# A change to a kernel

A Trainium2 kernel in raw Bass. Each change is traced through the code before it is run; then its result is given, and at the end why.

## The inputs

From the reference program:

~~~python
D_MODEL = 1024
BATCH = 1
SEQ = 512
DEPTH = 2
PLE_DIM = 256
ROPE_THETA = 500000.0
MAX_POS_OFFSET = 4096
A_HEAD_DIM = 64
A_HEADS = D_MODEL // (2 * A_HEAD_DIM)
A_ROT = A_HEAD_DIM // 4
A_PATTERNS = ((128, 1), (512, 4), (2048, 16))
B_HEADS = D_MODEL // 128
B_Q_LORA = 3 * D_MODEL // 8
B_KV_LORA = D_MODEL // 4
B_NOPE = 64
B_ROPE = 32
B_V = 64
C_HEAD_DIM = 64
C_HEADS = D_MODEL // (2 * C_HEAD_DIM)
C_ROT = C_HEAD_DIM // 4
D_FF = 256 * math.ceil(8 * D_MODEL / 3 / 256)
CONV_WIDTH = 3
Q_BLOCK = 128
LN_EPS = 1e-5
RMS_EPS = 1e-6
NEG_INF = -1e30
N_AB = (DEPTH + 1) // 2
N_C = DEPTH // 2
ALPHA = (2 * DEPTH) ** 0.25
BETA = (8 * DEPTH) ** -0.25
A_WIDTH = A_HEADS * A_HEAD_DIM
AB_IN = 3 * A_WIDTH + B_Q_LORA + B_KV_LORA + B_ROPE
AB_MIX = A_WIDTH + B_HEADS * B_V
C_QK = C_HEADS * 2 * C_HEAD_DIM
C_MIX = C_HEADS * 2 * C_HEAD_DIM
N_BRANCH = 4
BRANCH_WIDTH = D_MODEL // N_BRANCH
HEAD_DIM = 64
NSA_HEADS = BRANCH_WIDTH // HEAD_DIM
NSA_CMP_LEN = 32
def setup_inputs(seed=0):
    out = dict(first_inputs(seed))
    for name, value in second_inputs(seed + 1).items():
        if name != "x":
            out[name + "_2"] = value
    return out
def setup_inputs(seed=0):
    import zlib
    import numpy as np
    out = dict(_drawn_inputs(seed))
    spreads = {}
    factors = {'ab_q_norm': 8.0,
     'ab_kv_norm': 8.0,
     'c_subln': 8.0,
     'ffn_conv_b': 7.645,
     'cmp_pos_2': 5.358,
     'cmp_b1_2': 21.996,
     'cmp_b2_2': 8.0}
    for name, (base, spread) in spreads.items():
        noise = np.random.default_rng([zlib.crc32(name.encode()), seed]).standard_normal(out[name].shape)
        drawn = base * np.exp(spread * noise) if base else spread * noise
        out[name] = __import__('jax').numpy.asarray(drawn.astype(out[name].dtype))
    for name, factor in factors.items():
        out[name] = (out[name] * factor).astype(out[name].dtype)
    return out
~~~

## The kernel

This version passes the check below. Parts that the changes do not touch are left out, as marked.

~~~python
import math
from contextlib import ExitStack
import numpy as np
import concourse.bass as bass
from concourse import mybir
F32 = mybir.dt.float32
F32R = mybir.dt.float32r
BF16 = mybir.dt.bfloat16
I32 = mybir.dt.int32
ALU = mybir.AluOpType
ACT = mybir.ActivationFunctionType
AX_X = mybir.AxisListType.X
P = 128
S = 512
D = 1024
KD = D // P
ST = S // P
DEPTH = 2
HD = 64
A_HEADS = 8
B_HEADS, B_NOPE, B_ROPE, B_QK = 8, 64, 32, 96
# ... lines 22 to 29 left out
ROPE_THETA, MASK = 500000.0, -1e30
# ... lines 31 to 105 left out
        kind, at = key[0], key[1:]
# ... lines 107 to 132 left out
        elif kind in ("gate", "up"):
# ... lines 134 to 217 left out
def table_pack():
# ... lines 219 to 240 left out
    log_count = np.where(count > 0, np.log(np.maximum(count, 1)), MASK).astype(np.float32)
# ... lines 242 to 296 left out
UNITS = attention_units()
# ... lines 298 to 327 left out
def build(nc, dram, out):
    ctx = ExitStack()
    with ctx:
        def sb(name, shape, dt=F32):
            return ctx.enter_context(nc.sbuf_tensor(name, shape, dt))
        def sem(name):
            return ctx.enter_context(nc.semaphore(name))
        REGION = 134
        ring = sb("ring", [P, RING, BLK])
        w_parts = [sb("w_hi", [P, RING, BLK], F32R), sb("w_lo", [P, RING, BLK], F32R)]
# ... lines 338 to 348 left out
        work = sb("work", [P, 6, S])
        prob, rope_tmp = work[:, 0:4, :], work[:, 4:6, :]
# ... lines 351 to 358 left out
        rownorm = sb("rownorm", [P, 8])
# ... lines 360 to 367 left out
        banks = ctx.enter_context(nc.psum_tensor("bank", [P, 8, S], F32))
        psum = [banks[:, i, :] for i in range(8)]
# ... lines 370 to 395 left out
        ident, ones = tab("ident", P), tab("ones", P)
# ... lines 397 to 413 left out
        v_ab = place(80, ST, A_HEADS * HD)
        k_b = place(92, 8, S)
        q_rope = place(124, 2, S)
        log_count = place(108, ST, S)
# ... lines 418 to 461 left out
        conv_x, conv_b = prob[:, 0:2, :], rstd
# ... lines 463 to 475 left out
        split_hi, split_ready = sem("split_hi"), sem("split_ready")
# ... lines 477 to 479 left out
        later_in, late_in, unit_set = sem("later_in"), sem("late_in"), sem("unit_set")
        half_done, block_done = sem("half_done"), sem("block_done")
# ... lines 482 to 485 left out
        v_stored = sem("v_stored")
        rope_raw, rope_split, rope_perm, roped = sem("rope_raw"), sem("rope_split"), sem("rope_perm"), sem("roped")
        rope_freed, rope_sined = sem("rope_freed"), sem("rope_sined")
        lat_raw, qb_stored, kb_stored = sem("lat_raw"), sem("qb_stored"), sem("kb_stored")
        squared, summed, std_ready, normed = sem("squared"), sem("summed"), sem("std_ready"), sem("normed")
        scored, maxed, exped, scaled = sem("scored"), sem("maxed"), sem("exped"), sem("scaled")
        c_summed, c_upper_ready = sem("c_summed"), sem("c_upper_ready")
        second_upper, second_split = sem("second_upper"), sem("second_split")
        turned, pt_stored, weighed, attended = sem("turned"), sem("pt_stored"), sem("weighed"), sem("attended")
# ... lines 495 to 501 left out
        conv_mid, conv_done, gelu_done, hid_ready = (sem("conv_mid"), sem("conv_done"), sem("gelu_done"),
                                                     sem("hid_ready"))
        conv_mid2 = sem("conv_mid2")
# ... lines 505 to 510 stand in the diff
        stored, prepared, spread = sem("stored"), sem("prepared"), sem("spread")
        compress_step, cleared, gated = sem("compress_step"), sem("cleared"), sem("gated")
        sig_ready, merged, merge_link, x_next = sem("sig_ready"), sem("merged"), sem("merge_link"), sem("x_next")
        out_stored = sem("out_stored")
        T = {}
        T["v"] = Tally([("A", i) for i in range(4)] + [("B", i) for i in range(4)] + [("C", i) for i in range(8)])
# ... lines 517 to 558 left out
        T["second"] = Tally([(key, layer) for layer in range(DEPTH) for key in SECOND_UPPER])
# ... lines 560 to 568 left out
        first_c = TURN_AT[("C", 0), 0]
        def blend_slot(t, c):
            return work[:, 2 * ((t - first_c) % 3) + c, :]
        def scaled_bank(i, n):
# ... lines 573 to 578 stand in the diff
            return tile.rearrange("p (b r) -> p b r", r=32)[:, :, 0]
        block = ctx.enter_context(nc.Block())
        def done(key):
            return AT[key] + 1
# ... lines 583 to 585 left out
        def _(sp):
            for s in range(RING):
                sp.dma_start(ring[:, s, :], dram["weights"][s]).then_inc(full[s], 16)
            lo = TABS["log_count"]
# ... lines 590 to 606 left out
        def _(pe):
            def half_of(n, h):
                pe.wait_ge(split_ready, 2 * n + (h + 1))
            def arrived(key, h=0):
                half_of(AT[key], h)
                return both(w_parts, np.s_[:, AT[key] % RING, :])
            def passes(bank, lhs, rhs, start, stop):
                pe.matmul(bank, lhs[0], rhs[0], start=start, stop=False, skip_group_check=True)
                pe.matmul(bank, lhs[0], rhs[1], start=False, stop=False, skip_group_check=True)
                return pe.matmul(bank, lhs[1], rhs[0], start=False, stop=stop, skip_group_check=True)
            def cols_of(pair, lo, n):
                return pair[0][:, lo:lo + n], pair[1][:, lo:lo + n]
            def project(key, bank, rhs, ready=None, halfway=None):
                w = arrived(key)
                for k in range(KD):
                    if k == KD // 2:
                        mm.then_inc(half_done, 1)
# ... lines 624 to 630 left out
            def moved(k):
                return both(moving, np.s_[:, k, :])
            def project_half(key, bank, rhs, h):
# ... lines 634 to 636 left out
                mm.then_inc((half_done, block_done)[h], 1)
            def project_pair(first, two_banks, ready):
# ... lines 639 to 641 left out
                for k in range(KD):
# ... lines 643 to 646 left out
                    for h in range(2):
                        mm = passes(two_banks[h], cols_of(w[h], k * P, P), moved(k), k == 0, k == KD - 1)
                        if k == KD - 3:
                            mm.then_inc(half_done, 1)
                        if k == KD - 1:
                            mm.then_inc(block_done, 1)
            def project_third(key, bank, part):
                w = arrived(key)
                for j in range(8 * part, 8 * part + 8):
                    k, p = divmod(j, 3)
                    if j == 12:
                        mm.then_inc(half_done, 1)
                        arrived(key, 1)
                    mm = pe.matmul(bank, cols_of(w, k * P, P)[p == 2], moved(k)[p == 1], start=(j == 0), stop=(j == 23),
# ... lines 661 to 680 left out
            def tokens_values(keys, lhs, banks, width, per, ready=None):
                for i, key in enumerate(keys):
                    w = arrived(key)
                    if ready:
                        pe.wait_ge(parts_ready, T["parts"][ready + (i * per + per - 1,)])
                    for j in range(per):
                        if j == per // 2:
                            mm.then_inc(half_done, 1)
                            arrived(key, 1)
                        for st in range(ST):
                            k = i * per + j
                            mm = passes(banks[st], cols_of(lhs(k), st * P, P), cols_of(w, j * width, width), k == 0,
                                        k == len(keys) * per - 1)
                    mm.then_inc(block_done, 1)
# ... lines 695 to 701 stand in the diff
                    for a, b in ((0, 0), (0, 1), (1, 0)):
                        for c in range(2):
                            q_part, k_part = in_parts(u, i)[c]
                            mm = pe.matmul(at[c], q_part[a][:, i * P:i * P + P], k_part[b][:, 0:w], start=(a + b == 0),
# ... lines 706 to 714 left out
            def heads_in_pairs(units, q, k, v, extra, causal=False, seed=None, between=None, last_rope=None,
                               second=None, opened=None, in_parts=None):
                turns = [(u, i) for u in units for i in range(ST)]
                halves = [(u, h) for u in units for h in range(2)]
                def values(u, h, tiles):
                    g = GROUP_AT[u]
                    opens = not seed or u[0] == "fox"
                    last = 2 * h + 1 if causal else ST - 1
                    for t in tiles:
                        if t == 0:
                            pe.wait_ge(pt_stored, TURN_AT[(u, 2 * h + 1)] + 1)
                            if h == 0 and seed and u[0] != "win":
                                pe.wait_ge(attended, g)
                                if u[0] == "slc":
                                    seed(u)
                            elif h == 0 and not seed and g >= 2:
                                pe.wait_ge(attended, g - 1)
                        lo = max(t * P - 2 * P * h, 0) if causal else 0
                        for c in range(2):
                            mm = pe.matmul(out_bank(u)[HD * c:HD * c + HD, 2 * P * h + lo:2 * P * h + 2 * P], v(u, t, c),
                                           pt_half[:, h, c, t, lo:2 * P], start=(opens and h == 0 and t == 0),
                                           stop=(t == last), skip_group_check=True)
                    if h == 1 and tiles[-1] == last and u[0] != "slc":
                        mm.then_inc(weighed, 1)
# ... lines 739 to 741 left out
                for u, i in turns[:AHEAD]:
                    if second and i == 1:
                        second()
# ... lines 745 to 752 left out
                for n, (u, i) in enumerate(turns):
# ... lines 754 to 756 left out
                    if t >= 1:
                        pe.wait_ge(pt_stored, t)
                    for c in range(2):
# ... lines 760 to 766 stand in the diff
                    if n >= 2:
                        u, h = halves[n // 2 - 1]
                        values(u, h, tiles_of(h, n % 2))
                u, h = halves[-1]
                values(u, h, [*tiles_of(h, 0), *tiles_of(h, 1)])
            def heads_blended(units, q, k, v, rhs, in_parts):
                turns = [(u, i) for u in units for i in range(ST)]
                def values(u, t):
                    g = GROUP_AT[u]
                    if t == 0:
                        pe.wait_ge(pt_stored, TURN_AT[(u, ST - 1)] + 1)
                        pe.wait_ge(attended, g - 1)
                    mm = pe.matmul(psum[6 + g % 2], v(u, t), pt[:, g % 2, t, :], start=(t == 0), stop=(t == ST - 1),
                                   skip_group_check=True)
                    if t == ST - 1:
                        mm.then_inc(weighed, 1)
# ... lines 783 to 789 left out
                for n, (u, i) in enumerate(turns):
# ... lines 791 to 795 left out
                    for kt in range(ST):
                        mm = pe.transpose(psum[4 + t % 2][:, kt * P:kt * P + P], blend_slot(t, 0)[:, kt * P:kt * P + P], ident)
                    mm.then_inc(turned, 1)
# ... lines 799 to 804 left out
                    if n >= ST:
                        values(turns[n - ST][0], i)
                for i in range(ST):
                    values(units[-1], i)
# ... lines 809 to 842 left out
            def feed_forward(i):
# ... lines 844 to 849 left out
                def gate_and_up(it, par):
                    pe.wait_ge(hid_ready, 2 * it + (par + 1 + KF * layer))
                    for half in range(2):
# ... lines 853 to 855 left out
                        for k in range(KD):
                            if k == KD // 2:
                                mm.then_inc(half_done, 1)
# ... lines 859 to 866 left out
                for h in range(2):
                    banks = psum[4:8] if h == 0 else psum[0:4]
                    d0 = AT[("down", layer, h, 0)]
                    def down(b, it, first=False, last=False):
# ... lines 871 to 874 left out
                        for j in range(2):
                            if j:
                                mm.then_inc(half_done, 1)
# ... lines 878 to 892 left out
            def project_first_p(layer):
                pe.wait_ge(parts_ready, T["parts"][("p", layer)])
                half_of(AT[("pleproj", layer, 0)], 1)
                for n, bank in enumerate(FIRST_P_BANK):
                    for k in range(2):
                        mm = passes(psum[bank][:], cols_of(first_p_parts, k * S + n * P, P), both(p_parts, np.s_[:, k, :]),
                                    k == 0, k == 1)
                        if (n, k) == (2, 0):
                            mm.then_inc(half_done, 1)
# ... lines 902 to 904 left out
            def project_p(layer, half):
                key = ("pleproj", layer, half)
                w = arrived(key)
                for k in range(2):
                    if k:
                        mm.then_inc(half_done, 1)
# ... lines 911 to 927 left out
            def mixer_a():
                tokens_values([("vA", i) for i in range(4)], moved, [psum[i][:] for i in range(4)], S, 2, ready=("x", 0))
                pe.wait_ge(inputs_in, 16 * N_INPUTS)
                for n in range(5):
                    if n < 4:
                        pe.wait_ge(v_stored, T["v"][("A", n)])
# ... lines 934 to 938 left out
                for k in range(KD):
                    if k == 5:
                        arrived(("kpe", 0), 1)
                    mm = passes(psum[1][0:B_QK, :], cols_of(w, k * B_QK, B_QK), moved(k), k == 0, k == KD - 1)
                    if k == 5:
                        mm.then_inc(half_done, 1)
                mm.then_inc(block_done, 1)
                for t in range(7):
# ... lines 947 to 954 left out
                    project(("qkA", t), psum[t % 4][:], moved, halfway=turn_last)
# ... lines 956 to 958 left out
            def mixer_b():
                pe.wait_ge(parts_ready, T["parts"][("lat", 4)])
                for i in range(3):
                    w = arrived(("qup", i))
                    for c in range(2):
                        n = 2 * i + c
                        if n >= 4:
                            pe.wait_ge(attended, GROUP_AT[("A", n - 2)] + 1)
                        for k in range(3):
                            if 3 * c + k == 4:
                                mm.then_inc(half_done, 1)
                                arrived(("qup", i), 1)
                            mm = passes(psum[n if n < 4 else n + 2][:], cols_of(w, (3 * c + k) * P, P), moved(k), k == 0, k == 2)
# ... lines 972 to 974 left out
                w = arrived(("kvk", 0))
                for j in range(4):
                    if j == 2:
                        mm.then_inc(half_done, 1)
                        arrived(("kvk", 0), 1)
# ... lines 980 to 983 left out
                    for k in range(2):
                        lo = j * 2 * P + k * P
                        mm = passes(psum[j][:], cols_of(w, lo, P), moved(3 + k), k == 0, k == 1)
# ... lines 987 to 1000 stand in the diff
                    return qk_a[half(c), u[1], :] if u[0] == "A" else q_b[0:B_QK, 2 * u[1] + c, :]
                def k(u, c):
                    return qk_a[half(c), 4 + u[1], :] if u[0] == "A" else k_b[0:B_QK, 2 * u[1] + c, :]
                def v(u, t, c):
                    lo = HD * (2 * u[1] + c)
                    return v_ab[:, t, lo:lo + HD]
                def opened():
# ... lines 1008 to 1013 stand in the diff
                        project_half(("qkA", 7), psum[7][:], moved, 1)
                    elif n == 3:
                        turn_pairs(("qkA", 7), perm_a, P, late_bank=psum[7])
                    elif n == 5:
# ... lines 1018 to 1024 stand in the diff
                    pe.wait_ge(x_ple, KD if half else KD - 2)
                    tokens_values([("vC", 4 * half + i) for i in range(4)], moved_c,
                                  [psum[4 * (1 - half) + i][:] for i in range(4)], S, 2, ready=("x", 1))
                for t in range(15):
                    if t < 4:
                        pe.wait_ge(v_stored, T["v"][("C", t + 2 if t < 2 else t + 4)])
                    else:
                        pe.wait_ge(rope_freed, ROPE_AT[("qkC", t - 4)] + 1)
                    if t == 4:
                        pe.wait_ge(v_stored, T["v"][("C", 5)])
                    project(("qkC", t), psum[C_BANK[t]][:], moved_c,
                            halfway=(lambda: turn_pairs(("qkC", t - 1), perm_a, P)) if t else None)
            def heads_c():
# ... lines 1038 to 1043 left out
                heads_blended([u for u in UNITS if u[0] == "C"], lambda u, c: qk_c[half(c), u[1], :],
# ... lines 1045 to 1052 left out
                for n in range(C_HEADS):
# ... lines 1054 to 1057 left out
                    pe.matmul(psum[4 + n % 4][:], ident[:, row:row + 1].broadcast_to([P, P]), rstd[:, g, :], start=True,
# ... lines 1059 to 1066 left out
            def compress(layer, i):
# ... lines 1068 to 1070 left out
                for l in range(8):
                    if l == 4:
                        mm.then_inc(half_done, 1)
# ... lines 1074 to 1110 left out
            def project_second(layer):
# ... lines 1112 to 1139 left out
                pe.wait_ge(second_split, T["second"][("fq0", layer)])
                project(("fk", layer, 1), psum[2][:], rhs)
                compress(layer, 3)
                pe.wait_ge(second_split, T["second"][("fq1", layer)])
# ... lines 1144 to 1151 left out
                pe.wait_ge(second_split, T["second"][("fk0", layer)])
# ... lines 1153 to 1156 left out
                pe.wait_ge(second_split, T["second"][("fk1", layer)])
# ... lines 1158 to 1169 left out
            def heads_second(layer):
# ... lines 1171 to 1199 left out
                heads_in_pairs([u for u in UNITS if len(u) == 3 and u[1] == layer], None, None, v, extra, in_parts=parts_second, causal=True, seed=seed,
                               between=gate_third, second=conv_read, opened=pools_read)
            def merge(layer):
                n0 = AT[("merge", layer, 0, 0)]
                per = N_BRANCH + 1
                with pe.Fori(0, KD // 4) as it:
                    for d in range(4):
                        for i in range(N_BRANCH):
# ... lines 1208 to 1211 left out
                            for k in range(KD):
                                if k == KD // 2:
                                    mm.then_inc(half_done, 1)
# ... lines 1215 to 1222 left out
                        for i in range(N_BRANCH):
                            if i == 2:
                                mm.then_inc(half_done, 1)
# ... lines 1226 to 1231 left out
                def out_part(n, tiles):
                    key = ("out2", layer, n)
                    w = arrived(key)
                    for k in tiles:
                        if k == KD // 2:
                            mm.then_inc(half_done, 1)
# ... lines 1238 to 1266 left out
        def _(act):
# ... lines 1268 to 1272 left out
            def raw(job, dst, src, scale=1.0, bias=None):
                if bias is None:
                    ins = act.activation(dst, src, ACT.Copy, scale=scale)
                else:
                    ins = act.activation(dst, src, ACT.Identity, bias=bias, scale=scale)
                ins.then_inc(rope_raw, 1)
            def raw_upper(job, src, scale=1.0, late=False):
# ... lines 1280 to 1283 left out
                act.activation(hi, src, ACT.Copy, scale=scale).then_inc(rope_raw, 1)
            def upper(key, dst, src):
                act.activation(dst, src, ACT.Copy).then_inc(hi_ready, 1)
            def values(keys, blk, dst, src):
                act.wait_ge(block_done, done(blk))
                for i, _ in enumerate(keys):
                    act.activation(dst(i), src(i), ACT.Copy).then_inc(v_stored, 1)
            def deviation(key, bank, count, eps, buf):
                act.wait_ge(summed, T["summed"][key])
                act.activation(std[:, buf, :], bank[:], ACT.Sqrt, bias=eps, scale=1.0 / count).then_inc(std_ready, 1)
            def attention(units, causal=False, masked=False, between=None):
                turns = [(u, i) for u in units for i in range(ST)]
                def copy_turned(u, i):
                    t = TURN_AT[(u, i)]
                    act.wait_ge(turned, t + 1)
                    kt, lo = i + 1 if causal else ST, i % 2 * P
                    act.activation(pt_half[:, i // 2, :, 0:kt, lo:lo + P],
                                   banks[:, 4:6, 0:kt * P].rearrange("p c (k q) -> p c k q", k=kt),
                                   ACT.Copy).then_inc(pt_stored, 1)
                for n, (u, i) in enumerate(turns):
                    t = TURN_AT[(u, i)]
# ... lines 1305 to 1313 stand in the diff
                        between(n)
                    if n:
                        copy_turned(*turns[n - 1])
                copy_turned(*turns[-1])
                if between:
                    between(len(turns) + 1)
            def attention_c(units):
                turns = [(u, i) for u in units for i in range(ST)]
                def copy_turned(u, i):
                    t, g = TURN_AT[(u, i)], GROUP_AT[u]
                    act.wait_ge(turned, t + 1)
                    if i == 0:
                        act.wait_ge(weighed, g - 1)
                    act.activation(pt[:, g % 2, :, i * P:i * P + P], psum[4 + t % 2].rearrange("p (k q) -> p k q", k=ST),
                                   ACT.Copy).then_inc(pt_stored, 1)
                def finish(u):
                    g = GROUP_AT[u]
                    act.wait_ge(weighed, g + 1)
                    act.activation(mix[:, u[1], :], psum[6 + g % 2], ACT.Copy).then_inc(attended, 1)
                    act.activation(square[:, u[1], :], psum[6 + g % 2], ACT.Square).then_inc(squared, 1)
                act.activation(table_in[:, 0:1], col("eps_ln"), ACT.Exp)
                for n, (u, i) in enumerate(turns):
                    t = TURN_AT[(u, i)]
                    act.wait_ge(turned, max(t - 2, first_c))
                    if n == 3:
                        act.wait_ge(block_done, done(("qkC", 15)))
                    if n >= 3:
                        copy_turned(*turns[n - 3])
                    for c in range(2):
                        act.wait_ge(maxed, 2 * t + c + 1)
                        at = 2 * (t % 4) + c
                        act.activation(blend_slot(t, c), psum[2 * (t % 2) + c], ACT.Exp, bias=negmax[:, at:at + 1],
                                       accum_out=rowsum[:, at:at + 1]).then_inc(exped, 1)
# ... lines 1347 to 1358 left out
            def setup():
# ... lines 1360 to 1365 left out
                lo = TABS["log_count"]
                act.dma_start(log_count, dram["tables"][:, lo:lo + ST * S].rearrange("p (q k) -> p q k", q=ST)).then_inc(
# ... lines 1368 to 1373 left out
                values(range(4), ("vA", 3), lambda i: v_ab[:, i, :], lambda i: psum[i])
# ... lines 1375 to 1377 left out
                act.activation(angle[:, :, :], rest[:, :, :], ACT.Sin, scale=0.5).then_inc(setup_act, 1)
                act.wait_ge(setup_dve, SETUP["lam_sums"])
                act.activation(neg_lam[:, 2:4], neg_lam[:, 0:2], ACT.Exp).then_inc(setup_act, 1)
            def mixer_a():
                act.wait_ge(constants_bf, 3)
                for n in range(5):
                    act.wait_ge(block_done, done(("lat", n)))
                    act.activation(lat[:, n, :], psum[n % 4][:], ACT.Copy).then_inc(lat_raw, 1)
                    act.wait_ge(lat_raw, n + 1)
                    act.activation(lat_square[:, n, :], lat[:, n, :], ACT.Square).then_inc(squared, 1)
                act.wait_ge(block_done, done(("kpe", 0)))
                raw_upper(("kpe",), psum[1][0:B_QK, :])
                for t in range(7):
                    act.wait_ge(block_done, done(("qkA", t)))
# ... lines 1392 to 1395 left out
            def mixer_b():
                act.wait_ge(block_done, done(("qup", 0)))
                for r in range(2):
                    raw_upper(("qB", r), psum[r][:], B_QK ** -0.5)
                for h in range(B_HEADS):
                    act.wait_ge(block_done, done(("qup", 1 + h // 4)))
                    bank = psum[2 + h // 2 if h < 4 else 4 + h // 2]
                    act.activation(q_b[0:B_NOPE, h, :], bank[HD * (h % 2):HD * (h % 2) + HD, :], ACT.Copy,
                                   scale=B_QK ** -0.5).then_inc(qb_stored, 1)
                act.wait_ge(block_done, done(("kvk", 0)))
# ... lines 1406 to 1412 stand in the diff
                    act.wait_ge(normed, T["normed"][("C", n)])
                    upper(("mix", layer, n), moving[0][:, n, :], mix[:, n, :])
            def scaled_ahead(i):
                tiles = z_ffn if i % 2 else z
                act.wait_ge(block_done, done(("down", i // 2, 0, 0) if i % 2 else ("mixout", i // 2, 0)))
                if i % 2:
                    act.wait_ge(x_joined, i // 2 + 1)
                for n in range(direct(i), KD):
                    act.activation(tiles[:, n, :], x[:, n, :], ACT.Copy, scale=ALPHA).then_inc(prescaled, 1)
            def keep_first_p(layer, n):
                if n < 3:
                    act.wait_ge(p_projected, 3 * layer + n + 1)
                else:
                    act.wait_ge(block_done, done(("pleproj", layer, 0)))
                act.activation(first_p[n], psum[FIRST_P_BANK[n]][:], ACT.Copy).then_inc(p_kept, 1)
            def norm_squares(i):
# ... lines 1429 to 1450 left out
                act.activation(drift, psum[5][:], ACT.Copy, scale=1.0 / D).then_inc(drift_ready, 1)
# ... lines 1452 to 1465 left out
            def feed_forward(i):
                layer = i // 2
                n0 = AT[("gate", layer, 0)]
                with act.Fori(0, KF // 2) as it:
                    for par in range(2):
# ... lines 1471 to 1473 left out
                        act.activation(conv_t[:, par, :], psum[par][:], ACT.Identity,
                                       scale=cols[:, bass.ds(2 * it + w1, 1)],
# ... lines 1476 to 1479 left out
                        act.activation(hid[0][:, 2 * it + par, :], gelu_t[:, par, :], ACT.Copy).then_inc(hid_hi, 1)
            def per_layer(layer):
                for n in range(KD):
                    act.wait_ge(block_done, done(("plegate", layer, n)))
# ... lines 1484 to 1499 left out
            def heads_ab(kind):
                if kind == "A":
                    act.activation(table_in[:, 0:1], col("eps_ln"), ACT.Exp)
                def last_keys(n):
# ... lines 1504 to 1510 stand in the diff
                    for st in range(ST):
                        act.activation(v_c[:, st, S * half:S * half + S], psum[4 * (1 - half) + st][:],
                                       ACT.Copy).then_inc(v_stored, 1)
                for t in range(15):
                    if t and c_in_parts(t - 1) is not None:
                        act.wait_ge(c_summed, c_in_parts(t - 1) + 1)
                        act.activation(c_upper[:, t - 1, :], psum[4 + ROPE_AT[("qkC", t - 1)] % 2][:],
                                       ACT.Copy).then_inc(c_upper_ready, 1)
                    act.wait_ge(block_done, done(("qkC", t)))
                    raw_upper(("qkC", t), psum[C_BANK[t]][:], HD ** -0.5 if t < 8 else 1.0)
            def heads_c():
                attention_c([u for u in UNITS if u[0] == "C"])
# ... lines 1523 to 1525 left out
            def gain(i, n):
# ... lines 1527 to 1530 left out
                if i < DEPTH:
                    act.activation(gained[0][:, n, :], x[:, n, :], ACT.Copy,
                                   scale=col("norm2_g", KD * i + n)).then_inc(hi_ready, 1)
# ... lines 1534 to 1541 left out
            def store(dst, src, func=ACT.Copy, **more):
                act.activation(dst, src, func, **more).then_inc(stored, 1)
            def project_second(layer):
                at = lambda key: act.wait_ge(block_done, done(key))
                def upper_second(key, src, scale=1.0):
                    if key[0] != "f":
                        act.wait_ge(roped, ROPE_AT[(key, layer)] + 1)
                    act.activation(second_parts[key][0][:, :], src, ACT.Copy, scale=scale).then_inc(second_upper, 1)
# ... lines 1550 to 1606 left out
                for g in range(4):
                    act.wait_ge(spread, 6 * layer + g + 3)
                    rows = slice(HD * (g % 2), HD * (g % 2) + HD)
                    store(mix[rows, 2 + g // 2, :], psum[4 + g][rows, :],
                          scale=col("pool_scale", 2 * layer + g // 2, rows))
            def upper_w1(layer, i):
                n = AT[("w1", layer, i)]
                act.wait_ge(full[n % RING], 16 * (n // RING) + 16)
                for h, spent in enumerate((half_done, block_done)):
                    at = slice(h * BLK // 2, (h + 1) * BLK // 2)
                    act.wait_ge(spent, n - RING + 1)
                    act.activation(w_parts[0][:, n % RING, at], ring[:, n % RING, at], ACT.Copy).then_inc(w1_upper, 1)
            def heads_second(layer):
                def gate_raw(n):
                    if n >= 4 and n % 3 == 1:
                        t = n // 3 - 1
                        act.wait_ge(block_done, done(("sgate", layer, t)))
# ... lines 1624 to 1653 left out
        def _(dve):
# ... lines 1655 to 1695 left out
            def normalize(key, tiles, gains, buf, behind=None, first=None, bank=None):
                dve.wait_ge(std_ready, T["std"][key])
                inverse(rstd[:, buf, :], std[:, buf, :], slice(0, P))
                by = rstd[:, buf, :] if bank is None else bank
                if first:
                    first()
                for n, (dst, src) in enumerate(tiles):
                    if bank is not None and n >= 3:
                        dve.wait_ge(parts_ready, T["parts"][("h2", key[1], n - 3)])
                    dve.scalar_tensor_tensor(out=dst, in0=src, scalar=gains(n), in1=by, op0=ALU.mult,
# ... lines 1706 to 1710 left out
            def attention(units, evacuate, causal=False, masked=False, gate=None, first=()):
                turns = [(u, i) for u in units for i in range(ST)]
                def normalised(u, i):
                    t = TURN_AT[(u, i)]
                    at = 2 * (t % 4)
                    w = (i + 1) * P if causal else S
# ... lines 1717 to 1723 stand in the diff
                    g = GROUP_AT[u]
                    dve.wait_ge(weighed, g + 1)
                    dve.tensor_copy(evacuate(u), out_bank(u)).then_inc(attended, 1)
                pending = [step if type(step) is tuple else (0, step) for step in first]
                for n, (u, i) in enumerate(turns):
                    t = TURN_AT[(u, i)]
                    w = (i + 1) * P if causal else S
# ... lines 1731 to 1741 stand in the diff
                                          negate=True).then_inc(maxed, 2)
                    if n:
                        normalised(*turns[n - 1])
                    before = units[max(n // ST - 1, 0)]
                    if i == 3 and n > ST and before[0] != "slc":
                        finish(before)
                    elif pending and pending[0][0] <= n:
                        pending.pop(0)[1]()
                normalised(*turns[-1])
                finish(units[-1])
                for _, step in pending:
                    step()
            def setup():
# ... lines 1755 to 1792 left out
                dve.tensor_copy(ident_bf[:], ident).then_inc(constants_bf, 1)
# ... lines 1794 to 1812 left out
            def latent_norms():
                steps = []
                for j, (name, lo, hi) in enumerate((("q_norm", 0, 3), ("kv_norm", 3, 5))):
# ... lines 1816 to 1819 left out
                    for n in range(lo, hi):
                        def scale(n=n, j=j, gain=col(name, n - lo)):
# ... lines 1822 to 1828 left out
            def mixed_steps():
                def split(n):
                    dve.wait_ge(block_done, done(("kvv", 0)))
                    dve.wait_ge(attended, GROUP_AT[("A" if n < 4 else "B", n % 4)] + 1)
                    split_here(("mix", 0, n), n, mix[:, n, :])
                return [(0 if n < 4 else ST * (n - 3) + 4, lambda n=n: split(n)) for n in range(KD)]
            def latent_steps():
# ... lines 1836 to 1838 left out
                for n in range(5):
                    def split(n=n):
                        if n == 0:
                            dve.wait_ge(block_done, done(("qkA", 7)))
# ... lines 1843 to 1855 left out
            def heads_ab(kind):
                if kind == "A":
                    dve.wait_ge(later_in, 16 * N_LATER)
                attention([u for u in UNITS if u[0] == kind], lambda u: mix[:, (0 if u[0] == "A" else 4) + u[1], :],
                          masked=kind == "A", first=latent_steps() if kind == "A" else mixed_steps())
# ... lines 1861 to 1876 left out
            def residual(i):
                layer = i // 2
                tiles = z_ffn if i % 2 else z
                def bank_of(n):
                    if i % 2 == 0:
                        dve.wait_ge(block_done, done(("mixout", layer, n)))
                        return psum[n % 4][:]
                    if n < 4:
                        dve.wait_ge(block_done, done(("down", layer, 0, KF // 2 - 1)))
# ... lines 1886 to 1888 left out
                    else:
                        dve.wait_ge(block_done, done(("down", layer, 1, KF // 2 - 1)))
# ... lines 1891 to 1932 left out
            def norm(i):
# ... lines 1934 to 1958 left out
                by = rstd[:, 0, :] if i % 2 else psum[7][:]
                link(dve.transpose(by, inverse_tmp[:, :].unsqueeze(2).broadcast_to([P, S // 32, 32])))
                dve.wait_ge(centered, sum(CENTRED[:i]) + ahead)
                for n in range(KD):
# ... lines 1963 to 1967 left out
                    dve.scalar_tensor_tensor(out=scaled_bank(i, n), in0=t[:, n, :], scalar=col(gain, KD * (i // 2) + n),
                                             in1=by, op0=ALU.mult, op1=ALU.mult).then_inc(normed, 1)
# ... lines 1970 to 2004 left out
            def per_layer(layer):
                for n in range(KD):
                    dve.wait_ge(ple_sig, KD * layer + n + 1)
                    dve.wait_ge(block_done, done(("pleproj", layer, 1)))
# ... lines 2009 to 2046 left out
            def heads_c():
                turns = [(u, i) for u in UNITS if u[0] == "C" for i in range(ST)]
                def invert(n):
                    t = TURN_AT[turns[n]]
                    at = 2 * (t % 4)
                    dve.wait_ge(exped, 2 * t + 2)
                    link(dve.reciprocal(rownorm[:, at:at + 2], rowsum[:, at:at + 2]))
                    dve.tensor_tensor(rownorm[:, at:at + 2], rownorm[:, at:at + 2], neg_lam[:, 4:6], ALU.mult).then_inc(inverted, 1)
# ... lines 2055 to 2061 left out
                for n, turn in enumerate(turns):
                    t = TURN_AT[turn]
                    dve.wait_ge(scored, t + 1)
                    dve.tensor_reduce(negmax[:, 2 * (t % 4):2 * (t % 4) + 2], banks[:, 2 * (t % 2):2 * (t % 2) + 2, :], AX_X, ALU.max,
                                      negate=True).then_inc(maxed, 2)
# ... lines 2067 to 2108 left out
            def rms(i):
# ... lines 2110 to 2114 left out
                def scale_bank(key, dst, bank):
                    dve.wait_ge(block_done, done((key, i)))
# ... lines 2117 to 2418 left out
~~~

## The check

Each version is built for the chip and then run in the instruction-level simulator with its race detector on. The run must end, and the outputs must be finite and agree with the reference within bounds. A version can fail by a data race, a semaphore race, a deadlock, NaN or inf, wrong values, a read of memory that it has not written, or a refusal by the build. The simulator fills memory that was never written with NaN and refuses most reads of bytes that still belong to an earlier tile.

## Change 1, to the kernel above

~~~diff
--- before.py
+++ after.py
@@ -505,6 +505,7 @@
         p_projected, p_kept = sem("p_projected"), sem("p_kept")
         p_loaded, ple_sig, ple_term, x_ple = sem("p_loaded"), sem("ple_sig"), sem("ple_term"), sem("x_ple")
         kpe_spread = sem("kpe_spread")
+        first_values = sem("first_values")
         inverted, p0_scaled = sem("inverted"), sem("p0_scaled")
         c_inverse, c_spread = sem("c_inverse"), sem("c_spread")
         constants_bf = sem("constants_bf")
@@ -573,6 +574,8 @@
             return psum[(4, 6, 2, 3)[2 * (i % 2) + n % 2]][:]
         def c_in_parts(t):
             return None if t % 8 >= C_PARTS else t if t < 8 else C_PARTS + t - 8
+        def prob_slot(u, t, c):
+            return work[:, 2 * (t % 3 if u[0] == "A" else t % 2) + c, :]
         def out_bank(u):
             return psum[6] if len(u) == 3 else psum[6 + GROUP_AT[u] % 2]
         def each_32(tile):
@@ -695,7 +698,7 @@
             def scores(u, i, q, k, extra, causal=False, in_parts=None):
                 t = TURN_AT[(u, i)]
                 if t >= 2:
-                    pe.wait_ge(exped, 2 * t - 2)
+                    pe.wait_ge(maxed if u[0] == "A" else exped, 2 * t - 2)
                 w = (i + 1) * P if causal else S
                 at = [banks[:, 2 * (t % 2) + c, 0:w] for c in range(2)]
                 if in_parts and in_parts(u, i):
@@ -760,7 +763,7 @@
                         pe.wait_ge(scaled, 2 * t + c + 1)
                         for kt in range(i + 1 if causal else ST):
                             mm = pe.transpose(psum[4 + c][:, kt * P:kt * P + P],
-                                              prob[:, 2 * (t % 2) + c, kt * P:kt * P + P], ident)
+                                              prob_slot(u, t, c)[:, kt * P:kt * P + P], ident)
                     mm.then_inc(turned, 1)
                     if between:
                         between(n)
@@ -987,14 +990,22 @@
                 mm.then_inc(block_done, 1)
                 pe.wait_ge(roped, ROPE_AT[("qB", 1)] + 1)
                 pe.wait_ge(qb_stored, 8)
-                tokens_values([("kvv", 0)], lambda k: moved(3 + k), [psum[4 + i][:] for i in range(4)], S, 2)
+                values_b(0)
+                values_b(1).then_inc(first_values, 1)
+            def values_b(st):
+                for k in range(2):
+                    w = arrived(("kvv", 0), k)
+                    mm = passes(psum[4 + st][:], cols_of(moved(3 + k), st * P, P), cols_of(w, k * S, S), k == 0, k == 1)
+                    if (st, k) == (3, 0):
+                        mm.then_inc(half_done, 1)
+                return mm
             def heads_ab(kind):
                 if kind == "A":
                     pe.wait_ge(v_stored, T["v"][("A", 3)])
                     pe.wait_ge(roped, ROPE_AT[("qkA", 5)] + 1)
                     pe.wait_ge(constants_bf, 3)
                 else:
-                    pe.wait_ge(kb_stored, 8)
+                    pe.wait_ge(kb_stored, 4)
                     pe.wait_ge(kpe_spread, B_HEADS // 2)
                 half = lambda c: slice(HD * c, HD * c + HD)
                 def q(u, c):
@@ -1008,6 +1019,13 @@
                     if kind == "A":
                         project_half(("qkA", 7), psum[7][:], moved, 0)
                     else:
+                        values_b(3).then_inc(block_done, 1)
+                        pe.wait_ge(v_stored, T["v"][("B", 1)])
+                def before_second():
+                    values_b(2)
+                    pe.wait_ge(kb_stored, B_HEADS)
+                def values_stored(n):
+                    if n == 1:
                         pe.wait_ge(v_stored, T["v"][("B", 3)])
                 def last_keys(n):
                     if n == 0:
@@ -1018,7 +1036,8 @@
                         pe.wait_ge(roped, ROPE_AT[("qkA", 7)] + 1)
                 heads_in_pairs([u for u in UNITS if u[0] == kind], q, k, v, lambda u: [],
                                last_rope=("qkA", 6) if kind == "A" else None, opened=opened,
-                               between=last_keys if kind == "A" else None)
+                               second=before_second if kind == "B" else None,
+                               between=last_keys if kind == "A" else values_stored)
             def mixer_c():
                 moved_c = lambda k: both(moving_c, np.s_[:, k, :])
                 for half in range(2):
@@ -1305,9 +1324,9 @@
                     w = (i + 1) * P if causal else S
                     for c in range(2):
                         act.wait_ge(maxed, 2 * t + c + 1)
-                        if c == 0 and t >= 2:
+                        if c == 0 and t >= 2 and not masked:
                             act.wait_ge(turned, t - 1)
-                        p, at = prob[:, 2 * (t % 2) + c, 0:w], 2 * (t % 4) + c
+                        p, at = prob_slot(u, t, c)[:, 0:w], 2 * (t % 4) + c
                         act.activation(p, p if masked else psum[2 * (t % 2) + c][:, 0:w], ACT.Exp, bias=negmax[:, at:at + 1],
                                        scale=-1.0 if masked else 1.0, accum_out=rowsum[:, at:at + 1]).then_inc(exped, 1)
                     if between:
@@ -1406,7 +1425,6 @@
                 for h in range(B_HEADS):
                     act.activation(k_b[0:B_NOPE, h, :], psum[h // 2][HD * (h % 2):HD * (h % 2) + HD, :],
                                    ACT.Copy).then_inc(kb_stored, 1)
-                values(range(4), ("kvv", 0), lambda i: v_ab[:, i, :], lambda i: psum[4 + i])
             def split_mix(layer, last, tiles):
                 act.wait_ge(block_done, done(last))
                 for n in tiles:
@@ -1504,7 +1522,17 @@
                     if n == 2:
                         act.wait_ge(block_done, done(("qkA", 7)))
                         raw_upper(("qkA", 7), psum[7][:], late=True)
-                attention([u for u in UNITS if u[0] == kind], masked=kind == "A", between=last_keys if kind == "A" else None)
+                def values_between(n):
+                    if n > 1:
+                        return
+                    if n == 0:
+                        act.wait_ge(first_values, 1)
+                    else:
+                        act.wait_ge(block_done, done(("kvv", 0)))
+                    for st in (2 * n, 2 * n + 1):
+                        act.activation(v_ab[:, st, :], psum[4 + st][:], ACT.Copy).then_inc(v_stored, 1)
+                attention([u for u in UNITS if u[0] == kind], masked=kind == "A",
+                          between=last_keys if kind == "A" else values_between)
             def mixer_c():
                 for half in range(2):
                     act.wait_ge(block_done, done(("vC", 4 * half + 3)))
@@ -1717,7 +1745,7 @@
                     dve.wait_ge(exped, 2 * t + 2)
                     link(dve.reciprocal(rownorm[:, at:at + 2], rowsum[:, at:at + 2]))
                     for c in range(2):
-                        p, by = prob[:, 2 * (t % 2) + c, 0:w], rownorm[:, at + c:at + c + 1]
+                        p, by = prob_slot(u, t, c)[:, 0:w], rownorm[:, at + c:at + c + 1]
                         g = gate(u, c, i) if gate else None
                         dve.tensor_scalar(p, p, by, g, ALU.mult, ALU.bypass if g is None else ALU.mult).then_inc(scaled, 1)
                 def finish(u):
@@ -1731,11 +1759,11 @@
                     b, at = 2 * (t % 2), 2 * (t % 4)
                     dve.wait_ge(scored, t + 1)
                     if masked:
-                        if t >= 2:
-                            dve.wait_ge(turned, t - 1)
+                        if t >= 3:
+                            dve.wait_ge(turned, t - 2)
                         for c in range(2):
                             dve.tensor_tensor_reduce(
-                                out=prob[:, b + c, :], in0=psum[b + c], in1=log_count[:, i, :], scale=-1.0, scalar=3.0e38,
+                                out=prob_slot(u, t, c), in0=psum[b + c], in1=log_count[:, i, :], scale=-1.0, scalar=3.0e38,
                                 op0=ALU.add, op1=ALU.min, accum_out=negmax[:, at + c:at + c + 1]).then_inc(maxed, 1)
                     else:
                         dve.tensor_reduce(negmax[:, at:at + 2], banks[:, b:b + 2, 0:w], AX_X, ALU.max,
~~~

### Trace

1. The hunks, in order.
- New semaphore `first_values`.
- `prob_slot`: `work` planes 2*(t%3)+c for A, 2*(t%2)+c otherwise.
- PE `scores`: A waits on `maxed` instead of `exped`.
- PE transposes read `prob_slot`.
- `values_b(st)` replaces `tokens_values` for `kvv` (banks 4..7, `half_done`, `block_done`), and `kb_stored` 8 becomes 4.
- `opened`, `before_second` and `values_stored` carry the rest of the values work and its waits.
- ACT: the `turned` wait goes for masked turns; exp uses `prob_slot`; the four value copies move to `values_between`.
- DVE: `normalised` and the masked reduce use `prob_slot`, and the reduce waits `turned >= t-2` from t=3.

2. Turn numbers. A has four units of four turns, t=0..15. B has 16..31 with groups 4..7, given the A, B, C order that the tallies show. All of t%3 in {0,1,2} gives planes 0..5, inside `work` [P,6,S]. Every operand is in SBUF or PSUM, used by the same engines as before.

3. Can the DVE overwrite a probability tile still being transposed? At t=3, slot 0 was turn 0's, and `turned >= 1` means turn 0 is done. At t=5, slot 2 was turn 2's, and the wait is 3. At t=15, slot 0 was turn 12's, and the wait is 13. Each is exact. The ACT exp is in place on the tile announced by `maxed`, so it inherits the DVE's wait. That closes the removed ACT wait.

4. Can PE scores overwrite a score bank still read? In A only `tensor_tensor_reduce` reads the bank, since the exp reads `p`. The reduce adds 1 per c, so turn t-2 ends at 2(t-2)+2 = 2t-2. At t=2 the wait is 2; at t=8 it is 14; at t=15 it is 28. B's first turn waits `exped >= 30`, the end of turn 14. The B exp reads PSUM and keeps the `exped` wait. Exact.

5. Statistics buffers. `negmax` and `rowsum` use t%4. Reduce(4) writes columns 0 and 1 after `normalised(0)` waited `exped >= 2`, at DVE trip 1. Exp(4) waits for `maxed` of turn 4, which follows that `normalised`. Closed.

6. Does the three-deep pipeline block itself? Reduce(5) needs turn 2's transposes, which need `scaled` of turn 2, made at DVE trip 3. PE's scores(5) need `maxed` 8, which is turn 3, also earlier. There is no cycle.

7. The A to B seam. Turn 15 now uses slot 0, and turn 16 also uses slot 0 (16%2). Exp(16)'s own wait is `turned >= 15`, which covers turns up to 14. Is turn 15's read open? Exp(16) waits `maxed` 33, which needs `scored` 17. PE issues scores(16) after turn 15's transposes, and the Trainium skill says MATMULs start and complete in program order. The read is finished. Turn 17 takes slot 1, whose last turn was 13. Closed.

8. Slot 2 is `rope_tmp` (`work[:, 4:6]`). Does a rope still use it in A? `("qkA", 6)` is turned at the opening and `("qkA", 7)` at PE trip 3, with `roped` of 7 awaited later. The permutation of 7 follows turn 3's transposes on the PE queue, so a rope product depending on it cannot hit turn 2's reads. It must also be over before reduce(5) writes slot 2. The rope code and the step list in `latent_steps` are left out, so which trip and which engine uses `rope_tmp` is not shown. This stays unproven either way.

9. `values_b` arithmetic. Per st it runs k=0,1 with `moved(3 + k)` and columns k*S of width S, start at k=0 and stop at k=1, as `tokens_values` did. Half 0 of the block is last read at (3,0), which carries `half_done`; (3,1) returns with `block_done`. `first_values` sits on (1,1), alone. No matmul is given two increments.

10. PSUM at the start of B. Heads 0..3 of `k_b` come from banks 0 and 1 (`h // 2`). `kb_stored >= 4` frees those for scores(16), which reads only heads 0 and 1. Scores(17) write banks 2 and 3; `before_second` precedes turn i=1 and waits for `B_HEADS` = 8. `values_b(2)` writes bank 6 beforehand: its `qup` contents were read by `qb_stored` 8, awaited in `mixer_b`. Bank 7 likewise for `values_b(3)`.

11. Banks 4 and 5 hold values 0 and 1 until ACT copies them. `opened` waits `T["v"][("B", 1)]` = 6. ACT does exp(16), then `values_between(0)` waits `first_values` and makes counts 5 and 6. Exp(16) needs only scores(16) and the DVE reduce, both before that PE wait. The call line of `opened` is left out; in A it starts a projection whose second half comes at trip 0, so it precedes `between(0)`. Transposes to bank 4 then follow the copies.

12. Banks 6 and 7. ACT's trip 1 waits `block_done` of `kvv` and makes counts 7 and 8. PE waits 8 in `between(1)`, and the first `values(u, 0)` is at trip 2. Before that, PE's trip 1 needs `pt_stored >= 17`, from `copy_turned(16)`, which ACT runs after `values_between(1)`. The latter needs only `values_b(3)`, already issued. No cycle. All of `v_ab` is written before its first B read. Its A readers precede `values_b(1)` on the PE queue, so ACT's overwrite is ordered.

13. `moving` planes 3 and 4. The DVE `mixed_steps` wait `block_done` of `kvv`, now signalled in `opened`. DVE's trip 0 blocks there after reduce(16). PE reaches `values_b(3)` needing `kb_stored` 8 and weight halves, with no later DVE result. Scores(17) wait `exped` 32, turn 15, already past. Closed.

14. Semaphore counts. `v_stored` still rises in the order A, B, C by ACT alone, `maxed` by DVE alone, and `first_values` once. `values_between` returns for n above 1, so the final call does nothing.

15. Weighing. The printed lines close on slots, banks, counts and cycles. The riskiest new access is reduce(2), (5) and so on into `work[:, 4:6]`, shared with `rope_tmp`. The printed protection is that the permutation of `("qkA", 7)` follows turn 3's transposes, and the rest is unseen. The forecast is a pass, with a data race there as the main alternative.

Verdict before the run: it passes the check (chance of passing: 62 in 100).

### Result

The version passed the check. It also gave the right result on a Trainium2 chip.

## Why change 1 passed

A near version failed with a data race:

~~~text
RaceCondition: Single-core race (core 0)
WRITE(w_hi) without proper synchronization with prior op READ(w_hi) which is PE instruction #786, but this WRITE is only synchronized with PE instructions through #778.
Prior Instruction I-1122 :  PE Matmult out=[dt.float32@bank_set+3584:[[4096, 128], [1, 512]]] in=[dt.float32r@w_hi_set:[[2048, 128], [1, 512]], dt.float32r@moving_lo_50_set+1920:[[4096, 128], [1, 128]]] start_tensor_calc=False stop_tensor_calc=False tile_size=(128, 128) tile_position=(0, 0) 
[cut]
~~~

From that version to this one:

~~~diff
--- before.py
+++ after.py
@@ -997,5 +997,5 @@
                     w = arrived(("kvv", 0), k)
                     mm = passes(psum[4 + st][:], cols_of(moved(3 + k), st * P, P), cols_of(w, k * S, S), k == 0, k == 1)
-                    if (st, k) == (2, 0):
+                    if (st, k) == (3, 0):
                         mm.then_inc(half_done, 1)
                 return mm
~~~

The easiest place to break is the release of the first half of the `kvv` weight block. `values_b` reads that half at k=0 for every st, and its calls are now spread over `mixer_b`, `before_second` and `opened`. The last k=0 reads belong to `values_b(3)`. The line `if (st, k) == (3, 0):` puts `half_done` on the last of their three passes, and the skill says MATMULs complete in program order, so the increment covers every earlier read of that half.

The near version put it on (2, 0). Its message names the read that was then exposed. Output offset 3584 is 7*512, so bank 7, st=3. The `moving_lo` offset 1920 is 3*512 + 3*128, plane 3 with token tile 3, so k=0. The operands `w_hi` and `moving_lo` make it the third pass of (3, 0), PE #786. The write of `w_hi` was ordered only through #778, likely the matmul that carried the early increment. The writer is likely the next block's upper part going into the same ring slot.

The rule, from code and message: a slot's half may be refilled only once its last read is complete, as an increment on that read or on a later PE matmul shows. The second half is released by `values_b(3).then_inc(block_done, 1)`, on (3, 1).

The moved score, probability and value-copy waits also recount correctly: for A, `maxed` 2t-2 ends turn t-2, and `turned` t-2 covers turn t-3.

The trace in hindsight. The forecast was right. Step 9 decided it: "Half 0 of the block is last read at (3,0)" is exactly what the near version violated.
Step 11 is false in "Exp(16) needs only scores(16) and the DVE reduce": B is not masked, so `act.wait_ge(turned, t - 1)` also asks `turned` 15, already met as step 7 recounts. No cycle follows.
Step 8 rested on left-out rope lines and stayed open; it also asked only about A, while the `qB` ropes after turn 14's slot 2 went untraced. The passing run settles both for the simulator, and the chip run gave the right result. The place of `opened` in step 11 and the turn and group numbers in step 2 were inferred: the `T["v"]` line prints the order A, B, C, but the lines that call `opened` and that set `TURN_AT` and `GROUP_AT` are left out.

To carry over. When one matmul block's work is split into calls issued at different places, find the last call that reads each half of the weight slot and check that the releasing increment sits on its last matmul that reads that half, or on a later one.
